# A change to a kernel

A Trainium2 kernel in Tile. Each change is traced through the code before it is run; then its result is given, and at the end why.

## The inputs

From the reference program:

~~~python
D_MODEL = 1024
BATCH = 1
SEQ = 256
DEPTH = 2
N_MIXERS = 2
N_NSA_LAYERS = (DEPTH + 1) // 2
N_DIFF_LAYERS = DEPTH // 2
HEAD_DIM = 64
ROPE_DIM = HEAD_DIM // 4
ROPE_THETA = 500000.0
NSA_HEADS = D_MODEL // HEAD_DIM
NSA_GROUPS = 4
NSA_HPG = NSA_HEADS // NSA_GROUPS
CMP_BLOCK = 32
CMP_STRIDE = 16
CMP_HIDDEN = 2 * HEAD_DIM
SEL_BLOCK = 64
SEL_TOPK = 16
WINDOW = 512
NSA_Q_CHUNK = 64
NSA_Q_W = NSA_HEADS * HEAD_DIM
NSA_KV_W = NSA_GROUPS * HEAD_DIM
NSA_IN = NSA_Q_W + 6 * NSA_KV_W + 3 * NSA_HEADS
DIFF_HEADS = D_MODEL // (2 * HEAD_DIM)
DIFF_V_DIM = 2 * HEAD_DIM
DIFF_W = DIFF_HEADS * 2 * HEAD_DIM
DIFF_IN = 3 * DIFF_W
ATT_BLOCK = 128
D_FF = 4 * D_MODEL
EPS = 1e-6
NEG_INF = -1e30
SEL_FORCE = 1e6
kernel_name = "hybrid_nsa_diffattn_adaln_trunk"
~~~

The reference program's inputs, by name, type and shape:

~~~text
x: float32 [1, 256, 1024]
c: float32 [1, 1024]
positions: int32 [1, 256]
ln_mix_g: float32 [2, 1024]
ln_mlp_g: float32 [2, 1024]
w_ada: float32 [2, 1024, 6144]
b_ada: float32 [2, 6144]
w_mlp_in: float32 [2, 1024, 4096]
w_mlp_out: float32 [2, 4096, 1024]
nsa_w_in: float32 [1, 1024, 2608]
nsa_b_gate: float32 [1, 48]
nsa_q_gain: float32 [1, 64]
nsa_k_gain: float32 [1, 3, 64]
nsa_pe_k: float32 [1, 32, 64]
nsa_w_ck1: float32 [1, 2048, 128]
nsa_w_ck2: float32 [1, 128, 64]
nsa_pe_v: float32 [1, 32, 64]
nsa_w_cv1: float32 [1, 2048, 128]
nsa_w_cv2: float32 [1, 128, 64]
nsa_w_out: float32 [1, 1024, 1024]
diff_w_in: float32 [1, 1024, 3072]
diff_q_gain: float32 [1, 64]
diff_k_gain: float32 [1, 64]
diff_lq1: float32 [1, 64]
diff_lk1: float32 [1, 64]
diff_lq2: float32 [1, 64]
diff_lk2: float32 [1, 64]
diff_subln_g: float32 [1, 128]
diff_w_out: float32 [1, 1024, 1024]
~~~

## The kernel

This version passes the check below. Parts that the changes do not touch are left out, as marked.

~~~python
import math
from contextlib import ExitStack
import concourse.bass as bass
import concourse.tile as tile
from concourse import mybir
from concourse._compat import with_exitstack
F32 = mybir.dt.float32
F32R = mybir.dt.float32r
I32 = mybir.dt.int32
AF = mybir.ActivationFunctionType
ALU = mybir.AluOpType
AX = mybir.AxisListType
PSUM = bass.MemoryType.PSUM
P = 128
# ... lines 15 to 26 left out
def body(ctx: ExitStack, tc: tile.TileContext, a):
    nc = tc.nc
    vec, act, pool, pe = nc.vector, nc.scalar, nc.gpsimd, nc.tensor
    cp = ctx.enter_context(tc.tile_pool(name="cp", bufs=1))
# ... lines 31 to 36 left out
    def bank(tag="tr"):
        return pp.tile([P, 512], F32, name=tag, tag=tag, bufs={"acc": 4, "sc": 2, "tr": 2}[tag])
    def tmp():
        return tp.tile([P, 512], F32, name="t", tag="t", bufs=6)
    def w4(name, dt=F32):
        return wp.tile([P, 1024], dt, name=name, tag="w", bufs=32)
    def q4():
        return w4("q4").rearrange("p (i s) -> p i s", i=4)
    def z4():
        return w4("z4", F32R).rearrange("p (i s) -> p i s", i=4)
    def small(shape, name, bufs=3, dt=F32):
        return sp.tile(shape, dt, name=name, tag=name, bufs=bufs)
    def split(h, l, src):
        act.copy(h, src)
        vec.tensor_tensor(l, src, h.bitcast(F32), op=ALU.subtract)
# ... lines 52 to 59 left out
    def take(g, n):
        for _ in range(n):
            f = next(g, None)
            if f is not None:
                yield f
    def chain(*gens):
        for g in gens:
            yield from g
# ... lines 68 to 73 left out
    def plan(*srcs, n=1024):
        items.append(srcs)
        units.append(("w", len(items) - 1, n))
        return len(units) - 1
    def plan_ada(l, c0, fin, with_pool):
        st = {}
        for k in range(KT):
            items.append([(whole, a["w_ada"][l, k * P : (k + 1) * P, c0 : c0 + 1024])])
            units.append(("a", len(items) - 1, st, k, fin, with_pool))
            yield
    def plan_ada_pe(src, fin, n=512, late=False):
        m = n // P
        for j in range(m):
            items.append(src(j))
        units.append(("p", len(items) - m, fin, n, late))
    def plan_first(k):
        def src(i):
            w = a["w_ada"][0, 512 * i : 512 * i + 512].rearrange("(k p) n -> p k n", p=P)
            return [((lambda r, e=e: k4(r)[:, :, P * e : P * e + P]), w[:, :, c0 : c0 + P])
                    for e, c0 in enumerate((P * k, D + P * k))]
        def fin(acc, bk):
            cs = ada_cols_pe(acc, bk)
            set_shift(0, 0, k, cs[:, 0:1])
            set_scale(0, 0, k, cs[:, 1:2])
        plan_ada_pe(src, fin, 256)
    done = {}
    raws = {}
    def issue(n):
        while pos["dma"] < min(len(items), n):
            i = pos["dma"]
            pos["dma"] += 1
            raws[i] = w4("wr")
            for f, src in items[i]:
                nc.sync.dma_start(f(raws[i]), src)
# ... lines 108 to 111 left out
    def ada_pe(rs, n, fin, hold, tag="tr"):
        m = n // P
        ps = bank(tag)
        for k in range(KT):
            c = k % 4
            w = rs[k * m // KT].rearrange("p (k n) -> p k n", n=n)[:, k % (KT // m)]
            pe.matmul(ps[32 * c : 32 * c + 32, 0:n], condz[:, k], w, start=k < 4, stop=k >= 4,
                      skip_group_check=True, tile_position=(0, 32 * c))
        acc = tmp()[:, 0:n]
# ... lines 121 to 123 left out
        else:
            hold.append(lambda: fin(acc, ps[:, n:]))
# ... lines 126 to 129 left out
    def do_unit(u, hold=None):
# ... lines 131 to 135 left out
        if kind == "w":
# ... lines 137 to 139 left out
            h, l = (w4(x, F32R)[:, 0:n] for x in ("wh", "wl"))
            with tc.high_priority(-50):
                hi(h, r[:, 0:n])
            def low():
                with tc.high_priority(-50):
                    lo.tensor_tensor(l, r[:, 0:n], h.bitcast(F32), op=ALU.subtract)
            if hold is None:
                low()
            else:
                hold.append(low)
            done[u] = (h, l)
        elif kind == "p":
            n = units[u][3]
            rs = [r] + [raws.pop(i + j) for j in range(1, n // P)]
            if units[u][4]:
                late.append((rs, n, units[u][2]))
            else:
                ada_pe(rs, n, units[u][2], hold)
        else:
            _, _, st, k, fin, with_pool = units[u]
            with tc.high_priority(-50):
                if k == 0:
                    st["acc"] = w4("acc")
# ... lines 163 to 165 left out
                elif with_pool:
                    vec.tensor_scalar(r, r, c, None, op0=ALU.mult)
                    pool.tensor_tensor(st["acc"], st["acc"], r, op=ALU.add)
                else:
                    vec.scalar_tensor_tensor(st["acc"], r, c, st["acc"], op0=ALU.mult, op1=ALU.add)
# ... lines 171 to 176 left out
    def use(u, only=False):
# ... lines 178 to 188 left out
    def weave(side, fill):
        for n in side:
            for _ in range(n or 0):
                next(fill, None)
        for _ in fill:
            pass
    first = cp.tile([P, P + 8], F32, name="first")
    ident, invf = first[:, 0:P], first[:, P : P + 8]
    consts = cp.tile([P, 384 + 34 + 8], F32, name="consts")
    stage = [small([P, 512], "qn", 2) for _ in range(2)]
# ... lines 199 to 211 left out
    for r0, n, src in ((0, 96, a["b_ada"].rearrange("l (j p) -> (l j) p", p=P)),
                       (96, 16, a["ln_mix_g"].rearrange("l (k p) -> (l k) p", p=P)),
                       (112, 16, a["ln_mlp_g"].rearrange("l (k p) -> (l k) p", p=P))):
        nc.sync.dma_start(brows[r0 : r0 + n, :], src)
# ... lines 216 to 230 left out
    def rsqrt_mean(ss, w, shape, name, bufs=3):
        m, r, t = (small(shape, name + c, bufs) for c in "mrt")
        vec.tensor_scalar(m, ss, 1.0 / w, EPS, op0=ALU.mult, op1=ALU.add)
        if shape[1] == 2:
            pool.tensor_tensor(r, m, nhalf.to_broadcast(shape), op=ALU.pow)
            return r
        act.activation(t, m, AF.Ln)
        act.activation(r, t, AF.Exp, scale=-0.5)
        vec.tensor_tensor(t, r, r, op=ALU.mult)
        vec.tensor_tensor(t, t, m, op=ALU.mult)
        vec.tensor_scalar(t, t, -0.5, 1.5, op0=ALU.mult, op1=ALU.add)
        vec.tensor_tensor(r, r, t, op=ALU.mult)
        return r
# ... lines 244 to 249 left out
    pe.transpose(cps[:, 2:10], c_rows, ident[0:8, 0:8])
    keep_warm(4)
    ccol = small([P, 8], "ccol", 1)
    vec.tensor_copy(ccol, cps[:, 2:10])
    cex = small([P, 8], "cex", 1)
    act.activation(cex, ccol, AF.Exp, scale=-1.0)
    act.preload_act_table_set("trig_and_small")
    vec.tensor_scalar(cex, cex, 1.0, None, op0=ALU.add)
    vec.reciprocal(cex, cex)
    cond = cp.tile([P, 8], F32, name="cond")
    vec.tensor_tensor(cond, ccol, cex, op=ALU.mult)
    vec.tensor_copy(condz[:, :, 0], cond)
    vec.tensor_copy(posf, posi)
    pe.transpose(cps[:, 0:2], posf, ident[0:2, 0:2])
    keep_warm(5)
    pcol = small([P, 2], "pcol", 1)
# ... lines 266 to 272 left out
    def ada_cols_pe(acc, bk=None):
# ... lines 274 to 276 left out
        for b in range(nb):
            pe.transpose(bk[:, b * P : (b + 1) * P], acc[:, b * P : (b + 1) * P], ident)
        cs = small([P, 8], "acs", 2)[:, 0:nb]
        vec.reduce_sum(cs, bk[:, 0 : nb * P].rearrange("p (b r s) -> p b r s", b=nb, s=32)[:, :, :, 0], axis=AX.X)
        return cs
    def ada_cols(acc, then):
        bk = bank()
# ... lines 284 to 286 left out
        row = tmp()[:, 0:256]
        act.copy(row, bk[:, 0:256])
        def back():
            bk = bank()
            for b in range(2):
                pe.transpose(bk[:, b * P : (b + 1) * P], row[:, b * P : (b + 1) * P], ident)
            cs = small([P, 8], "acs", 2)
            vec.tensor_copy(cs.rearrange("p (c b) -> p b c", b=2),
                            bk[:, 0:256].rearrange("p (b c s) -> p b c s", b=2, s=32)[:, :, :, 0])
            then(cs)
        pend.append(back)
    def set_shift(l, m, k0, cs):
        n = cs.shape[1]
        b0 = 48 * l + 24 * m + k0
        vec.tensor_tensor(modB[l, m][:, k0 : k0 + n], cs, bcol[:, b0 : b0 + n], op=ALU.add)
    def set_scale(l, m, k0, cs):
        n = cs.shape[1]
        b0 = 48 * l + 24 * m + 8 + k0
        c0 = 96 + 16 * m + 8 * l + k0
        A = modA[l, m][:, k0 : k0 + n]
        vec.tensor_tensor(A, cs, bcol[:, b0 : b0 + n], op=ALU.add)
        vec.scalar_tensor_tensor(A, A, 1.0, bcol[:, c0 : c0 + n], op0=ALU.add, op1=ALU.mult)
    def fin_shift(l, m):
        return lambda acc: ada_cols(acc, lambda cs: set_shift(l, m, 0, cs))
    def fin_scale(l, m):
        return lambda acc: ada_cols(acc, lambda cs: set_scale(l, m, 0, cs))
    def gate_bias(l, m):
        g = cp.tile([P, D], F32, name="g", tag="g", bufs=1)
        c0 = (2 + 3 * m) * D
        nc.gpsimd.dma_start(g, a["b_ada"][l : l + 1, c0 : c0 + D].to_broadcast([P, D]))
        return g
    def gate_half(g, n, acc):
        bk = bank()
        pe.matmul(bk, onesP, acc, start=True, stop=True)
        ns = slice(n * 512, (n + 1) * 512)
        vec.tensor_tensor(g[:, ns], bk, g[:, ns], op=ALU.add)
    def fin_gate(l, m):
        def f(acc):
            c0 = (2 + 3 * m) * D
            b = small([P, 256], "gb", 1)
# ... lines 327 to 332 left out
            row = tmp()[:, 0:256]
            vec.tensor_tensor(row, bk[:, 0:256], b, op=ALU.add)
# ... lines 335 to 337 left out
            nc.gpsimd.dma_start(g, d.rearrange("(o c) n -> o (c n)", o=1).to_broadcast([P, D]))
# ... lines 339 to 347 left out
    def plan_part_pe(l, m, j, late=False):
        g = {}
        def src(n):
# ... lines 351 to 363 left out
        return [lambda n=n: plan_ada_pe(src(n), fin(n), late=late) for n in range(2)]
# ... lines 365 to 371 left out
    def plan_rows(src3, c0, parts=((),) * 4):
        us = []
        for i in range(4):
            us.append(plan((k2, src3[:, 2 * i : 2 * i + 2, c0 : c0 + 512])))
# ... lines 376 to 383 left out
    U = {}
# ... lines 385 to 399 left out
    for n in range(2):
        for e in range(2):
            U["o", 0].append(plan_nsa_out(0, n, e))
            others(4 + 2 * n + e)
    for n in range(2):
        for e in range(2):
            U["o", 1].append(plan_nsa_out(1, n, e))
    def plan_mlp(l, extra):
# ... lines 408 to 410 left out
        def up(b):
            for f2 in range(2):
                c0 = b * 512 + f2 * 256
                U["up", l, b, f2] = []
                for e in range(2):
                    U["up", l, b, f2].append(plan((k4, w1[:, 4 * e : 4 * e + 4, c0 : c0 + 256])))
                    yield
        def down(b):
            for n in range(2):
                U["dn", l, b, n] = []
                for e in range(2):
                    U["dn", l, b, n].append(plan((k2, w2[:, 4 * b + 2 * e : 4 * b + 2 * e + 2, n * 512 : (n + 1) * 512])))
                    yield
        parts = chain(*(plan_part(*q) for q in extra))
        for b in range(NB):
            for _ in up(b):
                if b > 1:
                    next(parts, None)
            if b:
                for _ in down(b - 1):
                    if b > 1:
                        next(parts, None)
# ... lines 433 to 439 left out
    dg1 = chain(plan_part(1, 1, 0), plan_part(1, 1, 1))
    def one_k():
        next(dg1, None)
    U["dk", 0] = plan_rows(w_dif, 1024)
    for nm, c0, i in (("q", 0, 0), ("k", 1536, 1), ("q", 512, 1), ("v", 2048, 0), ("v", 2560, 1)):
        U["d" + nm, i] = plan_rows(w_dif, c0, [[one_k]] * 4)
# ... lines 446 to 448 left out
    def sum_sq(t, n, ss):
        act.activation(tmp(), xt[:, t, n * 512 : (n + 1) * 512], AF.Square, accum_out=ss[:, 0, n : n + 1])
        if n == 0:
            vec.tensor_scalar(ss[:, 1, 0:1], ss[:, 0, 0:1], 1.0 / D, EPS, op0=ALU.mult, op1=ALU.add)
        else:
            vec.scalar_tensor_tensor(ss[:, 1, 1:2], ss[:, 0, 1:2], 1.0 / D, ss[:, 1, 0:1], op0=ALU.mult, op1=ALU.add)
    pows = []
    def norm_halves(t, ss):
        r = small([P, 1], "lnr")
        pows.append(pool.tensor_tensor(r, ss[:, 1, 1:2], nhalf, op=ALU.pow))
        xh = [tmp(), tmp()]
# ... lines 460 to 463 left out
    def norm_rows(t, ss):
        return [xh for xh in norm_halves(t, ss)][1]
# ... lines 466 to 468 left out
    hf4 = [w4("hf").rearrange("p (k s) -> p k s", k=4) for _ in range(2)]
    held = []
    issue(8)
    sss = [small([P, 2, 2], "lnss") for _ in range(2)]
    nhs = []
    for t in range(2):
        for n in range(2):
            sum_sq(t, n, sss[t])
        nhs.append(norm_halves(t, sss[t]))
        next(nhs[t])
    xhs = [next(g) for g in nhs]
    def x_half(q, t):
        bk = bank()
        for j in range(4):
            pe.transpose(bk[:, j * P : (j + 1) * P], xhs[t][q][:, j * P : (j + 1) * P], ident)
# ... lines 484 to 486 left out
    ang = small([P, 2, 8], "ang", 1)
    for t in range(2):
        vec.tensor_scalar(ang[:, t], invf, pcol[:, t : t + 1], None, op0=ALU.mult)
    kk = small([P, 2, 8], "kk", 1)
    vec.tensor_scalar(kk, ang, INV2PI, RND, op0=ALU.mult, op1=ALU.add)
    vec.tensor_scalar(kk, kk, RND, None, op0=ALU.subtract)
    for c in PI2:
        vec.scalar_tensor_tensor(ang, kk, -c, ang, op0=ALU.mult, op1=ALU.add)
    aab = small([P, 2, 8], "aab", 1)
    vec.tensor_scalar(aab, ang, -1.0, None, op0=ALU.mult)
    vec.tensor_tensor(aab, aab, ang, op=ALU.max)
    vec.tensor_scalar(aab, aab, -1.0, HALF_PI, op0=ALU.mult, op1=ALU.add)
# ... lines 499 to 503 left out
    pe.transpose(cps[:, 0:P], brows, ident)
# ... lines 505 to 511 left out
    for r0, n, src in (
# ... lines 513 to 515 left out
    ):
        nc.gpsimd.dma_start(rows[r0 : r0 + n, :], src)
    for r0, n, src in ((33, 1, a["nsa_q_gain"]), (34, 3, a["nsa_k_gain"].rearrange("o j d -> (o j) d")),
                       (37, 1, a["diff_q_gain"]), (38, 1, a["diff_k_gain"])):
        nc.gpsimd.dma_start(rows[r0 : r0 + n, :].rearrange("p (h d) -> p h d", h=2),
                            src[:, None, :].to_broadcast([n, 2, 64]))
    gbg = cp.tile([P, 128], F32, name="gbg")
    for c0, src in ((0, a["nsa_q_gain"][:, 0:16]), (16, a["nsa_k_gain"][0, 1:2, 0:16]), (32, a["nsa_k_gain"][0, 2:3, 0:16]),
                    (48, a["diff_q_gain"][:, 0:16]), (64, a["diff_k_gain"][:, 0:16]), (80, a["nsa_b_gate"])):
        n = src.shape[1]
        nc.gpsimd.dma_start(gbg[:, c0 : c0 + n], src.to_broadcast([P, n]))
    for j, n in enumerate(("diff_lq1", "diff_lq2", "diff_lk1", "diff_lk2")):
        nc.gpsimd.dma_start(rows[40 + j : 41 + j, 0:64], a[n])
    b_kc, b_vc, b_ks = bank("acc"), bank("acc"), bank("acc")
    b_m = [bank("acc"), bank("sc")]
# ... lines 531 to 536 left out
    def kv_products(k):
# ... lines 538 to 542 left out
        for bk, c0 in ((b_kc, 0), (b_vc, 256)):
# ... lines 544 to 546 left out
        for t in range(2):
            ts = slice(t * P, (t + 1) * P)
            x_ = hh[:, k, ts], hl[:, k, ts]
            mm3(b_ks[:, t * 256 : t * 256 + 256], x_, w_(512, 256), st and t == 0, sp_)
            mm3(b_m[t][:, 0:256], x_, w_(768, 256), st, sp_)
            mm3(b_m[t][:, 256:512], x_, w_(1024, 256), False, sp_)
# ... lines 553 to 555 left out
    def kv_raw():
        for bk, copy in ((b_kc, vec.tensor_copy), (b_vc, act.copy)):
            c2 = tmp().rearrange("p (g j) -> p g j", g=4)
# ... lines 559 to 562 left out
            kc2.append(c2)
    w1c, w2c = [], []
    def load_compress():
        for w1n, w2n in (("nsa_w_ck1", "nsa_w_ck2"), ("nsa_w_cv1", "nsa_w_cv2")):
            w1v = a[w1n].rearrange("o (e m p) n -> p (o e) m n", p=P, e=2)
            for e in range(2):
                w1 = w4("w1c").rearrange("p (m n) -> p m n", m=8)
                nc.sync.dma_start(w1, w1v[:, e])
                w1c.append(w1)
            w2 = small([P, 64], "w2c", 2)
            nc.sync.dma_start(w2, a[w2n].rearrange("o p n -> (o p) n"))
            w2c.append(w2)
    def columns():
        cols = cp.tile([P, NR], F32, name="cols")
        cps = bank()
        pe.transpose(cps[:, 0:NR], rows, ident[0:NR, 0:NR])
# ... lines 579 to 582 left out
    subg = small([P, 1], "subg", 1)
    grot = cp.tile([P, 5], F32, name="grot")
    csg = cp.tile([P, 5, 2, 2, 2, 8], F32, name="csg")
    def tables():
        vec.tensor_scalar(subg, cols[:, 32:33], 1.0 - LAM_INIT, None, op0=ALU.mult)
        vec.tensor_copy(grot[:, 0:1], cols[:, 33:34])
        vec.tensor_copy(grot[:, 1:5], cols[:, 35:39])
        vec.memset(grot[0:16, :], 1.0)
        vec.memset(grot[64:80, :], 1.0)
        yield
        for j in range(5):
            vec.tensor_tensor(csg[:, j].rearrange("p c t r f -> p (c t) r f"),
                              trig.rearrange("p c t f -> p (c t) f")[:, :, None, :].to_broadcast([P, 4, 2, 8]),
                              gr[:, j].rearrange("p (r f) -> p r f", r=2)[:, None].to_broadcast([P, 4, 2, 8]), op=ALU.mult)
            if j % 2:
                yield
        yield
    do_unit(U["kv", 0][0])
    modulate(0)
    do_unit(U["kv", 0][1])
    for k in range(KT):
        g = kv_products(k)
        if k == 0:
            next(g)
        if k < KT - 1:
            do_unit(U["first", k + 1], held)
            for u in U["kv", k + 1]:
                do_unit(u)
        if k == 5:
            load_compress()
        if k == 0:
            ld_i = act.preload_act_table_set("natural_log_exp_and_others")
        else:
            next(g)
        if k < KT - 1:
            held.pop()()
        next(g)
        if k < 2:
            x_half(1, k)
        if k == 4:
            cols = columns()
            tabs = tables()
        if k < KT - 1:
            modulate(k + 1)
        else:
            kv_raw()
            pos["unit"] = U["q", 0][0]
            done_to(U["q", 0][1])
        next(g)
        if k > 3:
            next(tabs)
    pe2 = (cols[:, 0:16], cols[:, 16:32])
# ... lines 635 to 691 stand in the diff
                                   bk[ps_, 2 * i * P : (2 * i + 2) * P].rearrange("p (g s) -> p g s", g=2), AF.Copy,
                                   scale=grot[ps_, j : j + 1])
        return f
    def to_q4(dst, gain):
        def f(t, bk):
            act.activation(dst[:, :, t * P : (t + 1) * P], bk.rearrange("p (i s) -> p i s", i=4), AF.Copy, scale=gain)
        return f
    def proj_first(us):
        bks = [bank("acc") for _ in range(2)]
        ws = [use(u) for u in us]
        for t in range(2):
            ts = slice(t * P, (t + 1) * P)
            for k in range(KT):
                mm3(bks[t], (hh[:, k, ts], hl[:, k, ts]), ws[k // 2](k % 2 * 512, 512), k == 0, k == KT - 1)
        return bks
    def proj_rows(us):
        bks = [bank("acc") for _ in range(2)]
        def steps():
            for e, u in enumerate(us):
                w = use(u)
                for k2 in range(2):
                    k = 2 * e + k2
                    for t in range(2):
                        ts = slice(t * P, (t + 1) * P)
                        mm3(bks[t], (hh[:, k, ts], hl[:, k, ts]), w(k2 * 512, 512), k == 0, k == KT - 1)
                yield
        return bks, steps()
    kz = [new_kz() for _ in range(2)]
    vt = [w4("vt") for _ in range(2)]
    vcp = [v[:, 512:1024].rearrange("p (g i d) -> p g i d", g=2, i=4) for v in vt]
    gates = cp.tile([P, 2, 16, 3], F32, name="gates")
    gcmp = cp.tile([P, 2, 16], F32, name="gcmp")
    kcbd = cp.tile([P, 2, 2, 16], F32, name="kcbd")
    pool.memset(kcbd, 0.0)
    for br in range(2):
# ... lines 727 to 735 stand in the diff
            act.activation(gz, gz, AF.Exp, scale=-1.0)
# ... lines 737 to 743 stand in the diff
            z = w4("z").rearrange("p (m g c) -> p m g c", m=16, g=4)
            pool.memset(z[:, :, :, 15], 0.0)
            for mh in range(2):
                for g in range(4):
                    pool.tensor_tensor(z[:, 8 * mh : 8 * mh + 8, g, 0:15],
                                      kc2[kv][:, g, 8 * mh : 8 * mh + 120].rearrange("p (c m) -> p m c", m=8),
                                      pe2[kv][:, 8 * mh : 8 * mh + 8][:, :, None].to_broadcast([P, 8, 15]), op=ALU.add)
            zs.append(z)
            yield 0
        for m in range(16):
            for kv in range(2):
                pe.matmul(hb[64 * kv : 64 * kv + 64, 0:P], zs[kv][:, m].rearrange("p g c -> p (g c)"),
                          w1c[2 * kv + m // 8][:, m % 8], start=m == 0, stop=m == 15, skip_group_check=True)
        he = small([P, P], "he", 1)
        act.activation(he, hb[:, 0:P], AF.Exp, scale=-1.0)
        vec.tensor_scalar(he, he, 1.0, None, op0=ALU.add)
        vec.reciprocal(he, he)
        vec.tensor_tensor(he, hb[:, 0:P], he, op=ALU.mult)
        yield 1
        tb = bank()
        pe.transpose(tb[:, 0:P], he, ident)
        hid = small([P, 4, 16], "hid", 1)
        vec.tensor_copy(hid.rearrange("p g c -> p (g c)"), tb[:, 0:64])
        hidv = tmp()[:, 0:256].rearrange("p (q i c) -> p q i c", q=2, i=4)
        vec.tensor_copy(hidv, tb[:, 64:P].rearrange("p (q c) -> p q c", q=2)[:, :, None, :].to_broadcast([P, 2, 4, 32]))
        yield 1
        kb = bank()
        for h in range(2):
            pe.matmul(kb[64 * h : 64 * h + 64, 0:32], w2c[0], hid.rearrange("p (gp h) c -> p h gp c", h=2)[:, h],
                      start=True, stop=True, skip_group_check=True)
        sq = small([P, 32], "csq", 1)
        act.activation(sq, kb[:, 0:32], AF.Square)
        for gp in range(2):
            vb = bank()
            pe.matmul(vb[:, 0:64], hidv[:, gp].rearrange("p i c -> p (i c)"), w2c[1], start=True, stop=True)
            vec.tensor_tensor(vt[gp][:, 512:1024].rearrange("p (e d) -> p e d", e=8),
                              vb[:, 0:64][:, None, :].to_broadcast([P, 8, 64]),
                              own[:, :, None].to_broadcast([P, 8, 64]), op=ALU.mult)
        yield 1
        sb = bank()
        pe.matmul(sb[:, 0:32], bdones, sq, start=True, stop=True)
        rr = rsqrt_mean(sb[:, 0:32], 64, [P, 32], "cr", 1)
        for h in range(2):
            ps_ = slice(64 * h, 64 * h + 64)
# ... lines 788 to 791 left out
    def cmp_branch(hf, qC):
        bk = bank()
        for i in range(4):
            pe.matmul(bk[32 * i : 32 * i + 32, 0:256], kcbd[:, hf].rearrange("p h c -> p (h c)"), qC[:, i], start=True,
                      stop=True, skip_group_check=True, tile_position=(0, 32 * i))
        sT = tmp()[:, 0:256]
        act.copy(sT, bk[:, 0:256])
        bk = bank()
        for t in range(2):
            pe.transpose(bk[:, t * P : (t + 1) * P], sT[:, t * P : (t + 1) * P], ident)
        sc = tmp()[:, 0:256].rearrange("p (t e c) -> p t e c", t=2, e=8)
        bv = bk[:, 0:256].rearrange("p (t e c) -> p t e c", t=2, e=8)
        mx = small([P, 2, 8], "cmx", 2)
        for t in range(2):
            vec.tensor_tensor(sc[:, t], bv[:, t], mcmp[:, t][:, None, :].to_broadcast([P, 8, 16]), op=ALU.add)
        vec.reduce_max(mx, sc, axis=AX.X)
        vec.tensor_tensor(sc, sc, mx[:, :, :, None].to_broadcast([P, 2, 8, 16]), op=ALU.subtract)
        act.activation(sc, sc, AF.Exp, scale=0.125)
        sm = small([P, 2, 8], "csm", 2)
        vec.reduce_sum(sm, sc, axis=AX.X)
        vec.reciprocal(sm, sm)
        gv = gcmp[:, :, 8 * hf : 8 * hf + 8].rearrange("p t (h i) -> p t i h", h=2)
        smv = sm.rearrange("p t (i h) -> p t i h", h=2)
        for t in range(2):
            vec.tensor_tensor(smv[:, t], smv[:, t], gv[:, t], op=ALU.mult)
        vec.tensor_tensor(sc, sc, sm[:, :, :, None].to_broadcast([P, 2, 8, 16]), op=ALU.mult)
        yield 1 - hf
        bk = bank()
        for t in range(2):
            pe.transpose(bk[:, t * P : (t + 1) * P], sc[:, t].rearrange("p e c -> p (e c)"), ident)
        pc = small([P, S], "pcT", 2)
        act.copy(pc, bk[:, 0:256])
        pcs[hf] = pc
    pcs = {}
    T2 = ((0, slice(0, 128)), (1, slice(128, 384)))
# ... lines 827 to 831 left out
    def mask_max(bks, pr, mx):
        for t, (bk, w, m) in enumerate(zip(bks, (P, S), (cmask[:, P:], cmask))):
            for h in range(2):
                vec.tensor_tensor_reduce(pr[:, h, T2[t][1]], bk[:, h * w : (h + 1) * w], m, 1.0, -3e38, ALU.add, ALU.max,
                                         mx(h, t))
    class Pair:
        def __init__(s, hf, i, qT):
            s.hf, s.i, s.qT = hf, i, qT
            s.mx, s.nb, s.sm = (small([P, 2, 2, 2], n) for n in ("mx", "nb", "sm"))
            s.pr = ap_.tile([P, 2, 2, 384], F32, name="pr", tag="pr", bufs=2)
            s.pts = {}
        def scores(s, br):
            mask_max(score_banks(s.qT[:, s.i], kz[br][:, s.hf]), s.pr[:, br],
# ... lines 845 to 859 left out
        def trans(s, br, h):
            tb = bank()
            for e in range(3):
                pe.transpose(tb[:, e * P : (e + 1) * P], s.pr[:, br, h, e * P : (e + 1) * P], ident)
            pt = small([P, 384], "pT", 4)
            act.copy(pt, tb[:, 0:384])
            s.pts[br, h] = pt
        def values(s, oh, ol):
            ob = bank()
            g0 = 2 * s.hf
            for br in range(2):
                for h in range(2):
                    vs = slice(256 * br + 64 * (g0 + h), 256 * br + 64 * (g0 + h) + 64)
                    pe.matmul(ob[64 * h : 64 * h + 64, 0:256], vt[0][:, vs], s.pts[br, h][:, 0:256], start=br == 0,
                              stop=False, skip_group_check=True)
                for h in range(2):
                    vs = slice(256 * br + 64 * (g0 + h), 256 * br + 64 * (g0 + h) + 64)
# ... lines 877 to 882 left out
    def pairs(hf, qT, prev=None):
# ... lines 884 to 904 left out
        left.append(prev)
# ... lines 906 to 914 left out
    def drain_last():
        yield from drain(left.pop())
    def out_proj(o, us0, us1, by_n=True):
        bks = [[bank("acc") for _ in range(2)] for _ in range(2)]
        def one(f, n, e, w, t):
            for i in (2 * e, 2 * e + 1):
                ts = slice(t * P, (t + 1) * P)
                mm3(bks[t][n], (o[f][0][:, i, ts], o[f][1][:, i, ts]), w((i - 2 * e) * 512, 512), f == 0 and i == 0,
                    f == 1 and i == 3)
        def first():
            for j, u in enumerate(us0):
# ... lines 926 to 937 left out
        return bks, first(), second()
    def residual(t, c0, cn, bk, g):
        ns = slice(c0, c0 + cn)
        y = tmp()[:, 0:cn]
        vec.tensor_tensor(y, bk, g[:, ns], op=ALU.mult)
        vec.tensor_tensor(xt[:, t, ns], xt[:, t, ns], y, op=ALU.add)
    def prenorm(l, m, t, ss):
        xh = norm_rows(t, ss)
        ts = slice(t * P, (t + 1) * P)
        yield
        for q in range(2):
            bk = bank()
            for j in range(4):
                pe.transpose(bk[:, j * P : (j + 1) * P], xh[q][:, j * P : (j + 1) * P], ident)
            h4 = tmp().rearrange("p (j s) -> p j s", j=4)
            for j in range(4):
                k = 4 * q + j
                if j < 1:
                    vec.tensor_scalar(h4[:, j], bk[:, j * P : (j + 1) * P], modA[l, m][:, k : k + 1], modB[l, m][:, k : k + 1],
                                      op0=ALU.mult, op1=ALU.add)
                    continue
                act.activation(h4[:, j], bk[:, j * P : (j + 1) * P], AF.Identity, scale=modA[l, m][:, k : k + 1],
                               bias=modB[l, m][:, k : k + 1])
            yield
            qs = slice(4 * q, 4 * q + 4)
            vec.tensor_copy(hh[:, qs, ts], h4)
            vec.tensor_tensor(hl[:, qs, ts], h4, hh[:, qs, ts].bitcast(F32), op=ALU.subtract)
            yield
    def sublayer_end(steps, bks, g, l, m, nxt, hold):
        flush()
        pre = {}
        def res(t, n):
            if n == 0:
                pre[t] = small([P, 2, 2], "lnss")
            residual(t, 512 * n, 512, bks[t][n], gates_row[g])
# ... lines 973 to 975 left out
        for i, (t, n) in enumerate(steps):
            if i < 3:
                done_to(nxt[i])
            else:
                next(pre[0])
            res(t, n)
            if i in (1, 2):
                next(pre[0])
# ... lines 984 to 989 left out
    def mlp(l):
# ... lines 991 to 993 left out
        def relu2(bk):
            r = tmp()
            act.activation(r, bk, AF.Relu)
            s2 = tmp()
            act.activation(s2, r, AF.Square)
            return s2
        def up_first(nb):
            zs = [(z4(), z4()) for _ in range(nb)]
            hid.update(enumerate(zs))
            ws = {}
            def products(b, t):
                ts = slice(t * P, (t + 1) * P)
# ... lines 1006 to 1013 left out
            def back(b, t, s2):
                ts = slice(t * P, (t + 1) * P)
                tb = bank()
                for j in range(4):
                    pe.transpose(tb[:, j * P : (j + 1) * P], s2[:, j * P : (j + 1) * P], ident)
# ... lines 1019 to 1027 left out
        def up(b):
            zh, zl = z4(), z4()
            bks = [bank("sc") for _ in range(2)]
            for f2 in range(2):
                for e, u in enumerate(U["up", l, b, f2]):
                    w = use(u)
                    for k4_ in range(4):
                        k = 4 * e + k4_
                        for f in range(2):
                            mm3(bks[f2][:, f * S : (f + 1) * S], w(k4_ * 256 + f * P, P), (hh[:, k], hl[:, k]),
                                k == 0 and f == 0, k == KT - 1)
                fs = slice(2 * f2, 2 * f2 + 2)
                split(zh[:, fs].rearrange("p f s -> p (f s)"), zl[:, fs].rearrange("p f s -> p (f s)"),
                      relu2(bks[f2]))
            hid[b] = (zh, zl)
        def down_part(b, zs, t, n, e, w):
            ts = slice(t * P, (t + 1) * P)
# ... lines 1045 to 1047 left out
        def down(b):
            zs = hid.pop(b)
            for n in range(2):
                for e, u in enumerate(U["dn", l, b, n]):
                    w = use(u)
                    for t in range(2):
                        down_part(b, zs, t, n, e, w)
        def last():
            zs = hid.pop(NB - 1)
            ws = [[use(u, True) for u in U["dn", l, NB - 1, n]] for n in range(2)]
            for t in range(2):
                for n in range(2):
                    if l == 0 or t * n == 0:
                        for e in range(2):
                            down_part(NB - 1, zs, t, n, e, ws[n][e])
                        yield t, n
                        continue
                    ts = slice(P, S)
                    rest = bank("sc")[:, 0:256]
                    for c0, out in ((0, acc[1][1][:, 0:256]), (256, rest)):
                        for f in range(4):
                            mm3(out, (zs[0][:, f, ts], zs[1][:, f, ts]), ws[1][f // 2](f % 2 * 512 + c0, 256),
                                c0 > 0 and f == 0, f == 3)
                        if c0 == 0:
                            yield t, n
                    acc[1].append(rest)
                    yield t, 2
        look[0], ahead_dma[0] = 6, 14
        halves[0] = [(act.copy, pool), (act.copy, vec), (act.copy, vec)]
        nb = 2
        up_first(nb)
        while held:
            held.pop(0)()
        for b in range(1, NB):
            if b >= nb:
                up(b)
            down(b - 1)
        return acc, last()
    look[0], ahead_dma[0] = 4, 10
    halves[0] = [(act.copy, pool), (vec.tensor_copy, vec)]
    bq0, g0 = proj_rows(U["q", 0])
    cg = compress()
    weave(chain(kv_post(), take(cg, 9)), g0)
# ... lines 1091 to 1101 stand in the diff
    sublayer_end(last, acc, (0, 1), 1, 0, U["dk", 0], held)
    look[0], ahead_dma[0] = 6, 8
    halves[0] = [(vec.tensor_copy, pool), (act.copy, vec), (act.copy, pool), (act.copy, vec)]
    o4 = [(z4(), z4()) for _ in range(2)]
    lp = small([64, 2], "lp", 1)
    vec.tensor_tensor(lp, cols[0:64, 40:42], cols[0:64, 42:44], op=ALU.mult)
    lps = bank()
    pe.matmul(lps[:, 0:2], onesP[0:64, :], lp, start=True, stop=True)
    le = small([P, 2], "le", 1)
    act.activation(le, lps[:, 0:2], AF.Exp)
    nlam = cp.tile([P, 1], F32, name="nlam")
    vec.tensor_tensor(nlam, le[:, 0:1], le[:, 1:2], op=ALU.subtract)
    vec.tensor_scalar(nlam, nlam, LAM_INIT, -1.0, op0=ALU.add, op1=ALU.mult)
    class Head:
        def __init__(s, h):
            s.h, s.i = h, h % 4
        def scores(s):
            s.qT = qTs[s.h // 4]
            s.mx, s.nb, s.sm = (small([P, 2, 2], n, 4) for n in ("dmx", "dnb", "dsm"))
            if s.h % 2 == 0:
                s.two = ap_.tile([P, 2, 2, 384], F32, name="pr", tag="pr", bufs=2)
            else:
                s.two = hs[s.h - 1].two
            s.pr = s.two[:, s.h % 2]
            mask_max(score_banks(s.qT[:, s.i], kz[s.h // 2][:, s.h % 2]), s.pr, lambda c, t: s.mx[:, t, c : c + 1])
            vec.tensor_scalar(s.nb, s.mx, -0.125, None, op0=ALU.mult)
        def exps(s):
            for c in range(2):
                for t, sl in T2:
                    act.activation(s.pr[:, c, sl], s.pr[:, c, sl], AF.Exp, scale=0.125, bias=s.nb[:, t, c : c + 1],
                                   accum_out=s.sm[:, t, c : c + 1])
        def combine(s):
            vec.reciprocal(s.sm, s.sm)
            vec.tensor_scalar(s.sm[:, :, 1], s.sm[:, :, 1], nlam, None, op0=ALU.mult)
            for t, sl in T2:
                vec.tensor_scalar(s.pr[:, 0, sl], s.pr[:, 0, sl], s.sm[:, t, 0:1], None, op0=ALU.mult)
                vec.scalar_tensor_tensor(s.pr[:, 0, sl], s.pr[:, 1, sl], s.sm[:, t, 1:2], s.pr[:, 0, sl],
                                         op0=ALU.mult, op1=ALU.add)
        def trans(s):
            tb = bank()
            for e in range(3):
                pe.transpose(tb[:, e * P : (e + 1) * P], s.pr[:, 0, e * P : (e + 1) * P], ident)
            s.pt = small([P, 384], "pT", 4)
            act.copy(s.pt, tb[:, 0:384])
        def values(s):
            ob = bank()
            hs = slice(s.h * P, (s.h + 1) * P)
            pe.matmul(ob[:, 0:P], s.pt[:, 0:P], vt[0][:, hs], start=True, stop=True)
            pe.matmul(ob[:, P:S], s.pt[:, P : 2 * P], vt[0][:, hs], start=True, stop=False)
            pe.matmul(ob[:, P:S], s.pt[:, 2 * P : 3 * P], vt[1][:, hs], start=False, stop=True)
            sq = tmp()[:, 0:P]
            ss = small([P, 2], "dss")
            for t in range(2):
                act.activation(sq, ob[:, t * P : (t + 1) * P], AF.Square, accum_out=ss[:, t : t + 1])
            r = rsqrt_mean(ss, 128, [P, 2], "dn")
            s.on = small([P, 512], "qn", 2)[:, 0:256].rearrange("p (t d) -> p t d", t=2)
            for t in range(2):
                vec.tensor_scalar(s.on[:, t], ob[:, t * P : (t + 1) * P], r[:, t : t + 1], None, op0=ALU.mult)
        def finish(s):
            bk = bank()
            for t in range(2):
                pe.transpose(bk[:, t * P : (t + 1) * P], s.on[:, t], ident)
            oh, ol = (z[:, s.i] for z in o4[s.h // 4])
            act.activation(oh, bk[:, 0:256], AF.Copy, scale=subg)
            vec.scalar_tensor_tensor(ol, bk[:, 0:256], subg, oh.bitcast(F32), op0=ALU.mult, op1=ALU.subtract)
    hs = [Head(h) for h in range(8)]
    def heads(steps):
        for x in steps.split():
            if x == ".":
                yield 1
            else:
                h = hs[int(x[1])]
                {"S": h.scores, "E": h.exps, "C": h.combine, "T": h.trans, "V": h.values, "F": h.finish}[x[0]]()
        yield 0
    def v_evac(j, bks):
        for t in range(2):
            act.copy(vt[t][:, 512 * j : 512 * j + 512], bks[t])
        yield 0
    kz = [new_kz() for _ in range(4)]
    vt = [w4("vt") for _ in range(2)]
    bk0 = proj_first(U["dk", 0])
# ... lines 1183 to 1197 stand in the diff
        bufs[nm, j], g = proj_rows(U["d" + nm, j])
        weave(chain(after(*last), heads(side)), g)
        last = nm, j
    bks, first, second = out_proj(o4, U["do", 0], U["do", 1], False)
    weave(chain(after(*last), heads("F2 V3 S7 E7 C6 T6 . F3 V4 C7 T7 . F4 V5 . V6 F5 V7 F6 F7")), first)
    sublayer_end(second, bks, (1, 0), 1, 1, U["up", 1, 0, 0] + U["up", 1, 0, 1], held)
    acc, last = mlp(1)
    ov = a["out"].rearrange("o (t p) d -> p (o t) d", p=P)
    flush()
    for t, n in last:
        c0, cn = (768, 256) if n == 2 else (512 * n, 512)
        residual(t, c0, cn, acc[t][n], gates_row[1, 1])
        if (t, n) == (1, 1):
            cn = 256
        (nc.scalar if n == 2 else nc.sync).dma_start(ov[:, t, c0 : c0 + cn], xt[:, t, c0 : c0 + cn])
def shape_constants():
    import numpy as np
    c = np.zeros((P, 512 + 8 + 34 + 8), np.float32)
    c[:, 0:128] = np.eye(P)
    c[:, 128:136] = np.float32(500000.0) ** (-np.arange(0, 16, 2, dtype=np.float32) / np.float32(16))
    p = np.arange(P)
    c[:, 264:392] = np.where(p[None, :] <= p[:, None], 0.0, NEG)
    c[:, 392:520] = (p[None, :] // 64) == (p[:, None] // 64)
    for t in range(2):
        tok = t * P + p
        for j in range(16):
            ok = (16 * j + 31 <= tok) & (j < 15)
            c[:, 520 + 16 * t + j] = np.where(ok, 0.0, NEG)
        c[:, 552 + t] = tok >= 31
    for e in range(8):
        c[:, 554 + e] = (p // 32 == e % 4) & (p // 16 % 2 == e // 4)
    return c
_INS = ['x', 'c', 'positions', 'ln_mix_g', 'ln_mlp_g', 'w_ada', 'b_ada', 'w_mlp_in', 'w_mlp_out', 'nsa_w_in',
        'nsa_b_gate', 'nsa_q_gain', 'nsa_k_gain', 'nsa_pe_k', 'nsa_w_ck1', 'nsa_w_ck2', 'nsa_pe_v', 'nsa_w_cv1',
        'nsa_w_cv2', 'nsa_w_out', 'diff_w_in', 'diff_q_gain', 'diff_k_gain', 'diff_lq1', 'diff_lk1', 'diff_lq2',
        'diff_lk2', 'diff_subln_g', 'diff_w_out']
def kernel(**inputs):
    import numpy as np
    import concourse.bacc as bacc
    from concourse.bass_utils import run_bass_kernel_spmd
    nc = bacc.Bacc("TRN2", target_bir_lowering=False, num_devices=1)
    arrays, args = {}, {}
    def add(name, arr):
# ... lines 1241 to 1243 left out
    for name in _INS:
        add(name, np.ascontiguousarray(inputs[name]))
    add("consts", shape_constants())
# ... lines 1247 to 1251 left out
~~~

## The check

Each version is built for the chip and then run in the instruction-level simulator with its race detector on. The run must end, and the outputs must be finite and agree with the reference within bounds. A version can fail by a data race, a semaphore race, a deadlock, NaN or inf, wrong values, a read of memory that it has not written, or a refusal by the build. The simulator fills memory that was never written with NaN and refuses most reads of bytes that still belong to an earlier tile. Tile gives a tile its slot at its first write; tiles of one tag take their slots in the order in which the code first writes them, while other ready work may be reordered; a deadlock over slots is found when the kernel is built.

## Change 1, to the kernel above

~~~diff
--- before.py
+++ after.py
@@ -635,57 +635,57 @@
     gq_full, gk0 = cols[:, 33:34], cols[:, 34:35]
     startup.close()
     ctx.enter_context(tc.issue_after(ld_i.ins))
-    def rope(q, j, t, nh):
-        q2 = q[:, :, 0:16].rearrange("p h (r f) -> p h r f", r=2)
-        A = small([P, 8, 2, 8], "ropeA", 1)[:, 0:nh]
-        B = small([P, 8, 2, 8], "ropeB", 1)[:, 0:nh]
+    def rope(q, tabs):
+        A, B = (small([P, 2, 8, 2, 8], n, 1) for n in ("ropeA", "ropeB"))
         for o, cs in ((A, 0), (B, 1)):
-            vec.tensor_tensor(o, q2, csg[:, j, cs, t][:, None, :, :].to_broadcast([P, nh, 2, 8]), op=ALU.mult)
-        vec.tensor_tensor(q[:, :, 0:8], A[:, :, 0], B[:, :, 1], op=ALU.subtract)
-        vec.tensor_tensor(q[:, :, 8:16], A[:, :, 1], B[:, :, 0], op=ALU.add)
-    def head_norms(blocks, j, nh, finish, perm=False, plain=None, fill=1):
-        n = nh * 64
-        rs, qs = [], []
-        for b in blocks:
-            sq = tmp()[:, 0:n]
+            for hs, j in tabs:
+                n = hs.stop - hs.start
+                vec.tensor_tensor(o[:, :, hs].rearrange("p t h r f -> p t h (r f)"), q[:, :, hs, 0:16],
+                                  csg[:, j, cs].rearrange("p t r f -> p t (r f)")[:, :, None, :].to_broadcast([P, 2, n, 16]),
+                                  op=ALU.mult)
+        vec.tensor_tensor(q[:, :, :, 0:8], A[:, :, :, 0], B[:, :, :, 1], op=ALU.subtract)
+        vec.tensor_tensor(q[:, :, :, 8:16], A[:, :, :, 1], B[:, :, :, 0], op=ALU.add)
+    def heads_T(q, finish):
+        for t in range(2):
+            bk = bank()
+            qt = q[:, t].rearrange("p h d -> p (h d)")
+            for i in range(4):
+                pe.transpose(bk[:, i * P : (i + 1) * P], qt[:, i * P : (i + 1) * P], ident)
+            finish(t, bk)
+    def head_norms(blocks, tabs, finish, perm=False, plain=None, fill=(1, 1, 1)):
+        ss = small([P, 2, 8], "hns")
+        q = w4("qn").rearrange("p (t h d) -> p t h d", t=2, h=8)
+        for t, hs, b in blocks:
+            n = hs.stop - hs.start
+            sq = tmp()[:, 0 : 64 * n]
             act.activation(sq, b, AF.Square)
-            ss = small([P, 8], "hns")[:, 0:nh]
-            vec.reduce_sum(ss, sq.rearrange("p (h d) -> p h d", d=64), axis=AX.X)
-            rs.append(rsqrt_mean(ss, 64, [P, nh], f"hn{nh}"))
-        yield fill
-        for b, r in zip(blocks, rs):
-            q = small([P, 512], "qn", 2)[:, 0:n]
-            qh, src = (z.rearrange("p (h d) -> p h d", d=64) for z in (q, b))
+            vec.reduce_sum(ss[:, t, hs], sq.rearrange("p (h d) -> p h d", d=64), axis=AX.X)
+        r = rsqrt_mean(ss.rearrange("p t h -> p (t h)"), 64, [P, 16], "hn").rearrange("p (t h) -> p t h", t=2)
+        yield fill[0]
+        for t, hs, b in blocks:
+            rt, n = r[:, t, hs], hs.stop - hs.start
             if perm:
-                for h in range(2):
-                    vec.tensor_tensor(qh.rearrange("p (i h) d -> p h i d", h=2)[:, h], src[:, 4 * h : 4 * h + 4],
-                                      r[:, 4 * h : 4 * h + 4, None].to_broadcast([P, 4, 64]), op=ALU.mult)
+                vec.tensor_tensor(q[:, t].rearrange("p (i h) d -> p h i d", h=2), b.rearrange("p (h i d) -> p h i d", h=2, i=4),
+                                  rt.rearrange("p (h i) -> p h i", h=2)[:, :, :, None].to_broadcast([P, 2, 4, 64]), op=ALU.mult)
             else:
-                vec.tensor_tensor(qh, src, r[:, :, None].to_broadcast([P, nh, 64]), op=ALU.mult)
-            qs.append(q)
-        yield fill
+                vec.tensor_tensor(q[:, t, hs], b.rearrange("p (h d) -> p h d", d=64),
+                                  rt[:, :, None].to_broadcast([P, n, 64]), op=ALU.mult)
+        yield fill[1]
         if plain is not None:
-            for t, q in enumerate(qs):
-                bk = bank()
-                for i in range(n // P):
-                    pe.transpose(bk[:, i * P : (i + 1) * P], q[:, i * P : (i + 1) * P], ident)
-                plain(t, bk)
-        for t, q in enumerate(qs):
-            rope(q.rearrange("p (h d) -> p h d", d=64), j, t, nh)
-        yield fill
-        for t, q in enumerate(qs):
-            bk = bank()
-            for i in range(n // P):
-                pe.transpose(bk[:, i * P : (i + 1) * P], q[:, i * P : (i + 1) * P], ident)
-            finish(t, bk)
+            heads_T(q, plain)
+        rope(q, tabs)
+        yield fill[2]
+        heads_T(q, finish)
+    def rows8(bks):
+        return [(t, slice(0, 8), b) for t, b in enumerate(bks)]
     def new_kz():
         k = w4("kz").rearrange("p (g h s) -> p g h s", g=2, h=2)
         for h in range(2):
             pool.memset(k[64 * (1 - h) : 64 * (1 - h) + 64, :, h], 0.0)
         return k
-    def to_kz(j, kzs):
+    def to_kz(js, kzs):
         def f(t, bk):
-            for i, k in enumerate(kzs):
+            for i, (j, k) in enumerate(zip(js, kzs)):
                 for h in range(2):
                     ps_ = slice(64 * h, 64 * h + 64)
                     act.activation(k[ps_, :, h, t * P : (t + 1) * P],
@@ -727,9 +727,7 @@
         for t in range(2):
             vps = b_m[t][:, 0:256] if br == 0 else b_v[t][:, 0:256]
             act.copy(vt[t][:, 256 * br : 256 * br + 256], vps)
-    def kv_post():
-        yield from head_norms([b_ks[:, 0:256], b_ks[:, 256:512]], 1, 4, to_kz(1, kz[0:1]))
-        yield from head_norms([b_m[0][:, 256:512], b_m[1][:, 256:512]], 2, 4, to_kz(2, kz[1:2]))
+    def gate_sums():
         for t in range(2):
             gz = small([P, 48], "gz", 2)
             vec.tensor_tensor(gz, b_v[t][:, 256:304], bg, op=ALU.add)
@@ -737,7 +735,15 @@
             vec.tensor_scalar(gz, gz, 1.0, None, op0=ALU.add)
             vec.reciprocal(gates[:, t].rearrange("p h j -> p (h j)"), gz)
             vec.tensor_scalar(gcmp[:, t], gates[:, t, :, 0], rowm[:, t : t + 1], None, op0=ALU.mult)
-        yield 0
+    def kv_post():
+        h4 = [slice(0, 4), slice(4, 8)]
+        hn = head_norms([(t, h4[0], b_ks[:, 256 * t : 256 * t + 256]) for t in range(2)]
+                              + [(t, h4[1], b_m[t][:, 256:512]) for t in range(2)],
+                              [(h4[0], 1), (h4[1], 2)], to_kz((1, 2), kz), fill=(1, 1, 1))
+        yield next(hn)
+        yield next(hn)
+        gate_sums()
+        yield from hn
     def compress():
         hb = bank()
         for kv in range(2):
@@ -1091,11 +1097,11 @@
     o4 = [(z4(), z4()) for _ in range(2)]
     bq1, g1 = proj_rows(U["q", 1])
     qT0, qC0 = q4(), q4()
-    weave(chain(head_norms(bq0, 0, 8, to_q4(qT0, grot[:, 0:1]), True, to_q4(qC0, gq_full)), cg, cmp_branch(0, qC0),
+    weave(chain(head_norms(rows8(bq0), [(slice(0, 8), 0)], to_q4(qT0, grot[:, 0:1]), True, to_q4(qC0, gq_full)), cg, cmp_branch(0, qC0),
                 pairs(0, qT0)), g1)
     qT1, qC1 = q4(), q4()
     bks, first, second = out_proj(o4, U["o", 0], U["o", 1])
-    weave(chain(head_norms(bq1, 0, 8, to_q4(qT1, grot[:, 0:1]), True, to_q4(qC1, gq_full), 0), cmp_branch(1, qC1),
+    weave(chain(head_norms(rows8(bq1), [(slice(0, 8), 0)], to_q4(qT1, grot[:, 0:1]), True, to_q4(qC1, gq_full), (0, 0, 0)), cmp_branch(1, qC1),
                 pairs(1, qT1, left.pop()), drain_last()), first)
     sublayer_end(second, bks, (0, 0), 0, 1, U["up", 0, 0, 0] + U["up", 0, 0, 1], held)
     acc, last = mlp(0)
@@ -1183,15 +1189,15 @@
     while held:
         held.pop(0)()
     bq0, gq = proj_rows(U["dq", 0])
-    weave(head_norms(bk0, 4, 8, to_kz(4, kz[0:2])), gq)
+    weave(head_norms(rows8(bk0), [(slice(0, 8), 4)], to_kz((4, 4), kz[0:2]), fill=(1, 1, 2)), gq)
     bufs = {("q", 0): bq0, ("k", 0): bk0}
     qTs = [q4(), q4()]
     def after(nm, j):
         b = bufs[nm, j]
         if nm == "v":
             return v_evac(j, b)
-        return head_norms(b, 4, 8, to_kz(4, kz[2 * j : 2 * j + 2])) if nm == "k" else head_norms(
-            b, 3, 8, to_q4(qTs[j], grot[:, 3:4]))
+        i, f = (4, to_kz((4, 4), kz[2 * j : 2 * j + 2])) if nm == "k" else (3, to_q4(qTs[j], grot[:, 3:4]))
+        return head_norms(rows8(b), [(slice(0, 8), i)], f, fill=(1, 1, 2) if nm == "k" else (1, 1, 1))
     last = "q", 0
     for nm, j, side in (("k", 1, ""), ("q", 1, ". S0 E0 . S1 C0 T0 E1"), ("v", 0, "S2 C1 T1 E2 . S3 C2 T2 E3"),
                         ("v", 1, "C3 T3 S4 . V0 S5 E4 . F0 V1 C4 T4 E5 . V2 F1 S6 E6 C5 T5")):
~~~

### Trace

1. Hunks in order.
   - `rope(q, tabs)`: both tokens' halves together. `ropeA`/`ropeB` become [P,2,8,2,8], bufs 1; `tabs` lists (head slice, table index).
   - `heads_T`: factored transposes, one "tr" bank per t.
   - `head_norms`: one `hns` [P,2,8], one `rsqrt_mean` of [P,16] under tags "hnm/hnr/hnt", and one q from `w4("qn")`, so tag "w" (32 slots) instead of `small(..., "qn", 2)`. `perm` is one op instead of two; `fill` is a tuple.
   - `rows8` is new; `to_kz` takes a tuple of j.
   - `gate_sums` is split out. `kv_post` merges the two k branches and runs the gates in the middle.
   - Calls for q0, q1, dk and dq are rewritten.

2. `rope` shapes. q is [P,2,8,64], so `q[:, :, hs, 0:16]` is [P,2,n,16]. `o[:, :, hs]` is [P,2,n,2,8], and (r f) merges because r steps 8 over f of 8: [P,2,n,16]. `csg[:, j, cs]` drops two dims of [P,5,2,2,2,8], leaving t,r,f; after the merge and `None` it broadcasts to [P,2,n,16]. Three free dims per operand is what `tables` already issues ([P,4,2,8] with a zero-step middle), and `s3s3d3_tt` is described by the Trainium skill's page on DVE scalar operands as three 3-D patterns. The final ops use `A[:, :, :, 0]`, [P,2,8,8] with strides 128, 16, 1, and `q[:, :, :, 0:8]`: again three free dims. Legal.

3. Is every byte of A and B written before the subtract? For q0, tabs is [(0:8, 0)], covering all heads. For kv_post, [(0:4,1),(4:8,2)] covers 0..3 then 4..7 for each of A and B. Complete. The arithmetic is q1·cos − q2·sin and q2·cos + q1·sin, as before, with t now an AP dimension. The subtract writes q columns 0:8 only after both products have read 0:16.

4. Table indices. `gbg` columns 16 and 32 hold the k gains 1 and 2, `csg` is built for j in 0..4, and `grot[:, 1:5]` copies `cols[:, 35:39]`. So j=1 for ks, 2 for the window branch, 3 diff q, 4 diff k: the new calls keep these.

5. `to_kz((1, 2), kz)`: transposes put heads 2i, 2i+1 in columns i·128. With ks in heads 0–3 and window k in 4–7, bank columns 0:256 are ks and 256:512 window. The loop reads `2 * i * P : (2 * i + 2) * P` for i=0 with j=1 into kz[0], i=1 with j=2 into kz[1]. Before, each branch had its own bank at i=0. Same contents. For dk, zip((4,4), two kz) gives both tables 4. `kz` is a closure name reassigned to four tiles later, but `kv_post` runs inside the first `weave`, ahead of that.

6. Perm multiply, t=0: output `q[:, t]` viewed (i h) → h i d gets strides 64, 128, 1. Input b as (h i d) has strides 256, 64, 1; `rt` [P,8] becomes [P,2,4,64] by zero step. Element (h,i) of the output sits at head 2i+h and takes source head 4h+i, exactly the old `4 * h : 4 * h + 4` loop. One PSUM tensor input (b) and one SBUF input: the PSUM rule of a single tensor input holds.

7. Statistics. `ss[:, t, hs]` is written for all four blocks of kv_post: t=0,1 × halves, 16 values. `rsqrt_mean` sees width 16, so takes the Ln/Exp path, not the `shape[1] == 2` pow path; widths 8 and 4 took it too. No unwritten element is read. With rows8, two blocks of eight heads fill the same 16.

8. kv_post control. `yield next(hn)` twice passes on fills 1, 1; then `gate_sums()`, then `yield from hn` runs plain (None), rope, yields 1 and does heads_T. The generator starts properly and finishes. `gates` and `gcmp` are written before `cmp_branch` and `pairs`, which run in the next weave.

9. PSUM banks. Do q0's "acc" banks wait on readers placed after them? `b_ks` and `b_m` are read last by the normalising multiplies between the first and second yields; previously b_m lasted into the second head_norms, and b_v was read at the end. All of these now finish by the third step, so every bank comes free no later than before. A g0 matmul issued after the first yield may need one, but those multiplies depend only on VectorE/ScalarE statistics and not on g0. `heads_T` uses two "tr" banks in turn, each evacuated by `finish` before the next; compress writes `hb` only after its own yields, and no fill opens a "tr" bank across a step in the printed lines.

10. Slots of "w". Can the new q overfill 32? It is one 1024-column tile, first written by the normalise step and last read by `heads_T`. Around it in the first weave are kz 2, vt 2, w1c 4, zs up to 2, plus prefetch. With `look` 4 and `ahead_dma` 10, if the latter counts from the same unit, that is 8 wh/wl, about 6 raw, 2 in use: 16. Total 10+16+1 = 27, plus perhaps one ada `acc`. In the second weave: kz 2, vt 2, qT0, qT1, qC1, o4 4, q, prefetch 16: about 28. In the diff phase: kz 4, vt 2, qTs 2, o4 4, q 1, with look 6 / ahead 8: 12+2+2, about 29.

11. The assumption in step 10 rests on `done_to`, `use` and the `late` list, which are left out. If some stretch already held 32, q would need a slot whose holder is released only later. The release of q itself needs no later "w" slot in the dk calls, whose `finish` writes into early-memset kz tiles; q4 outputs are first written by `to_q4` while q lives, adding the two already counted. Nothing printed shows an excess.

12. Tag "qn" of sp remains with `stage` and the `Head.values` tiles, [P,512], 2 bufs. Fewer users contend, and no name is orphaned. SBUF growth: rope +1024 B, hns +96 B, while the hn4 and hn8 tags give way to hn of 64 B tiles. About 1 KiB; the full total cannot be formed here.

13. WAR on the single-buffered ropeA/B and on q between `plain` and rope: `heads_T(q, plain)` reads q by PE before rope's in-place writes. These are tracked tile accesses, and Tile orders them with semaphores.

14. Callers. `after` unpacks `(i, f)` from a conditional between two tuples; fills (1,1,2) total 4, matching proj_rows' four steps, and weave drains leftovers anyway. q1's (0,0,0) makes no fill, as the old 0 did.

15. Weighing: shapes, indices and coverage close. The riskiest new access is `q = w4("qn")`, drawing on the shared 32-slot ring; the printed tile counts stay below 32, and its last reader `heads_T(q, finish)` follows quickly. The forecast is a pass, with a slot deadlock as the remaining risk.

Verdict before the run: it passes the check (chance of passing: 77 in 100).

### Result

The version passed the check. It also gave the right result on a Trainium2 chip.

## Why change 1 passed

A near version was refused by the build:

~~~text
AssertionError: matmul: the stationary operand (lhsT) lowers to [[1024, 128], [256, 2], [1, 64]], which must be a [K, M] pattern with exactly one free dimension (got 3 dims including the partition dim); slice or rearrange lhsT so its free dims merge (the compiler back end: "RHS AP can only have one free dimension")
  line 190, in weave: for n in side:
  line 67, in chain: yield from g
  line 670, in head_norms: heads_T(q, perm, plain)
  line 653, in heads_T: pe.transpose(bk[:, i * P : (i + 1) * P], qt[:, i], ident)
~~~

From that version to this one:

~~~diff
--- before.py
+++ after.py
@@ -646,10 +646,10 @@
         vec.tensor_tensor(q[:, :, :, 0:8], A[:, :, :, 0], B[:, :, :, 1], op=ALU.subtract)
         vec.tensor_tensor(q[:, :, :, 8:16], A[:, :, :, 1], B[:, :, :, 0], op=ALU.add)
-    def heads_T(q, perm, finish):
+    def heads_T(q, finish):
         for t in range(2):
             bk = bank()
-            qt = q[:, t].rearrange("p (h i) d -> p i h d", h=2) if perm else q[:, t].rearrange("p (i h) d -> p i h d", h=2)
+            qt = q[:, t].rearrange("p h d -> p (h d)")
             for i in range(4):
-                pe.transpose(bk[:, i * P : (i + 1) * P], qt[:, i], ident)
+                pe.transpose(bk[:, i * P : (i + 1) * P], qt[:, i * P : (i + 1) * P], ident)
             finish(t, bk)
     def head_norms(blocks, tabs, finish, perm=False, plain=None, fill=(1, 1, 1)):
@@ -664,12 +664,17 @@
         yield fill[0]
         for t, hs, b in blocks:
-            vec.tensor_tensor(q[:, t, hs], b.rearrange("p (h d) -> p h d", d=64),
-                              r[:, t, hs, None].to_broadcast([P, hs.stop - hs.start, 64]), op=ALU.mult)
+            rt, n = r[:, t, hs], hs.stop - hs.start
+            if perm:
+                vec.tensor_tensor(q[:, t].rearrange("p (i h) d -> p h i d", h=2), b.rearrange("p (h i d) -> p h i d", h=2, i=4),
+                                  rt.rearrange("p (h i) -> p h i", h=2)[:, :, :, None].to_broadcast([P, 2, 4, 64]), op=ALU.mult)
+            else:
+                vec.tensor_tensor(q[:, t, hs], b.rearrange("p (h d) -> p h d", d=64),
+                                  rt[:, :, None].to_broadcast([P, n, 64]), op=ALU.mult)
         yield fill[1]
         if plain is not None:
-            heads_T(q, perm, plain)
+            heads_T(q, plain)
         rope(q, tabs)
         yield fill[2]
-        heads_T(q, perm, finish)
+        heads_T(q, finish)
     def rows8(bks):
         return [(t, slice(0, 8), b) for t, b in enumerate(bks)]
~~~

It could most easily have broken at the transposes in `heads_T`, where q is the stationary operand. The message gives the rule: lhsT must be a [K, M] pattern with exactly one free dimension. With `perm`, the transposed pairs are source heads i and 4+i. The near version kept heads in source order and picked the pair with `"p (h i) d -> p i h d"`. In that view h steps 4 × 64 = 256 elements, so `qt[:, i]` lowered to `[[1024, 128], [256, 2], [1, 64]]`, two free dims that cannot merge. The build refused it at the `plain` call.

This version moves the permutation into the normalising multiply. Its output view `"p (i h) d -> p h i d"` has strides 64, 128, 1 and places source head 4h+i at head 2i+h. Each pair is then adjacent, `qt = q[:, t].rearrange("p h d -> p (h d)")` merges, and `qt[:, i * P : (i + 1) * P]` is a single run of 128. VectorE takes the strided write: three free dims, one PSUM input. The calls without `perm` paired adjacent heads in the near version too, so their slices merge (64 and 1); only the `perm` calls were exposed. `to_q4` gets the same pair order as the old two-op loop.

The trace in hindsight. The forecast was right. Step 6 comes nearest to the deciding lines: it recounts the permuted write correctly, though for values. No step asks whether the transposes' stationary operand has one free dim, the rule the near version broke.

Step 10 is false in "In the second weave: kz 2, vt 2, qT0, qT1, qC1": the second printed weave is the one with `g1`, which runs before `qT1, qC1 = q4(), q4()`. qT1 and qC1 belong to the third, and the `g1` weave, with qT0 and qC0, was never summed. Step 15's "the printed tile counts stay below 32" inherits this.

Steps 10 and 11 rest on left-out lines and guessed prefetch counts. The build and run settle the slot doubt; the chip gave the right result.

To carry over. When transposes are refactored to read a shared tile through a rearranged view, lower each stationary operand's strides and check that its free dims merge into one; a permutation that does not merge can sit in the preceding VectorE write.
